# A change to a kernel

A Trainium2 kernel in raw Bass. Each change is traced through the code before it is run; then its result is given, and at the end why.

## The inputs

From the reference program:

~~~python
D_MODEL = 2048
BATCH = 1
SEQ = 256
DEPTH = 1
GRID_W = 64
CTX_LEN = 256
F32 = jnp.float32
N_BRANCH = 4
RMS_EPS = 1e-6
CONV_DIM = 512
CONV_WIDTH = 31
LN_EPS = 1e-5
SSD_HEADS = 12
SSD_HEAD_DIM = 64
SSD_DIM = SSD_HEADS * SSD_HEAD_DIM
SSD_GROUPS = 4
SSD_STATE = 128
SSD_CONV = 5
SSD_CHUNK = 128
SSD_XBC = SSD_DIM + 2 * SSD_GROUPS * SSD_STATE
SSD_IN = SSD_DIM + SSD_XBC + 2 * SSD_HEADS
FOURIER_GROUPS = 4
FOURIER_GROUP_DIM = 128
FOURIER_DIM = FOURIER_GROUPS * FOURIER_GROUP_DIM
RWKV_HEADS = 8
RWKV_HEAD_DIM = 64
RWKV_DIM = RWKV_HEADS * RWKV_HEAD_DIM
DECAY_LORA = 64
ICL_LORA = 64
GATE_LORA = 128
GN_EPS = 64e-5
RWKV_IN = 3 * RWKV_DIM + 2 * DECAY_LORA + ICL_LORA + GATE_LORA
RWKV_OFFSETS = [RWKV_DIM, 2 * RWKV_DIM, 3 * RWKV_DIM, 3 * RWKV_DIM + DECAY_LORA, 3 * RWKV_DIM + 2 * DECAY_LORA, 3 * RWKV_DIM + 2 * DECAY_LORA + ICL_LORA]
REC_IN = SSD_IN + RWKV_IN
IN_DIM = REC_IN + 2 * CONV_DIM + FOURIER_DIM + N_BRANCH * D_MODEL
D_FF = 4 * D_MODEL
def setup_inputs(seed=0):
    out = dict(first_inputs(seed))
    for name, value in second_inputs(seed + 1).items():
        if name != "x":
            out[name + "_2"] = value
    return out
def setup_inputs(seed=0):
    import zlib
    import numpy as np
    out = dict(_drawn_inputs(seed))
    spreads = {}
    factors = {'rwkv_k_k': 3.94,
     'b_ada_2': 8.0,
     'g_mix_2': 7.969,
     'b_f_2': 3.07,
     'pool_scale_2': 8.0,
     'lru_conv_b_2': 200.0,
     'lru_wa_2': 6.148,
     'lru_ba_2': 200.0,
     'lru_bi_2': 200.0,
     'lru_lambda_2': 2.819,
     'g_ffn_2': 7.356,
     'ffn_conv_b_2': 53.02}
    for name, (base, spread) in spreads.items():
        noise = np.random.default_rng([zlib.crc32(name.encode()), seed]).standard_normal(out[name].shape)
        drawn = base * np.exp(spread * noise) if base else spread * noise
        out[name] = __import__('jax').numpy.asarray(drawn.astype(out[name].dtype))
    for name, factor in factors.items():
        out[name] = (out[name] * factor).astype(out[name].dtype)
    return out
~~~

## The kernel

This version passes the check below. Parts that the changes do not touch are left out, as marked.

~~~python
from contextlib import ExitStack
import numpy as np
import concourse.bass as bass
from concourse import mybir
ALU = mybir.AluOpType
ACT = mybir.ActivationFunctionType
AX = mybir.AxisListType
F32 = mybir.dt.float32
F32R = mybir.dt.float32r
P = 128
D = 2048
T = 256
KT = D // P
TT = T // P
GRID_W = 64
ROWS = T // GRID_W
CONV, CONV_TAPS = 512, 31
SSD_H, SSD_P, SSD_G, SSD_N, SSD_TAPS = 12, 64, 4, 128, 5
# ... lines 19 to 21 left out
RW_H, RW_N, RW_DIM = 8, 64, 512
# ... lines 23 to 26 left out
FFT = 512
# ... lines 28 to 38 left out
CT = CONV // P
ST = SSD_DIM // P
FT = FFT // P
RT = RW_DIM // P
XT_TILES = SSD_XBC // P
SLOTS = 4
G_SLOTS = 2
UNIT = KT * P
# ... lines 47 to 49 left out
    out, at = {}, 0
# ... lines 51 to 112 left out
        self.eng, self.sem, self.n = eng, sem, 0
# ... lines 114 to 119 left out
class Banks:
    def __init__(self, full, free):
        self.full, self.free, self.used = full, free, [0] * len(full)
    def take(self, bank, n=1):
        first = self.used[bank]
        self.used[bank] += n
        return bank, first
def branch_kernel(nc, x_t, ctx_t, vecs, consts, smalls, smalls2, c_rows, mod_u, mod_r, ada_r, conv_u, ssd_u, rw_u, gate_u, bo_u, wo_u,
                  mlp_u, in2_u, out2_u, ffn_u, down2_u, out_t):
    ctx = ExitStack()
    with ctx:
        def sb(name, shape):
            return ctx.enter_context(nc.sbuf_tensor(name, shape, F32))
        def sem(name):
            return ctx.enter_context(nc.semaphore(name))
# ... lines 135 to 144 left out
        rows_buf, c_row = rows4[:, 0:G_SLOTS, :], rows4[:, G_SLOTS:, :]
        g_acc = sb("g_acc", [P, G_SLOTS])
        csT = sb("csT", [P, KT, 2])
        modT = sb("modT", [P, 32, 2])
        modx = sb("modx", [P, 64])
        adaT = sb("adaT", [P, 96])
# ... lines 151 to 153 left out
        ps = ctx.enter_context(nc.psum_tensor("ps", [P, 8, 512], F32))
# ... lines 155 to 157 left out
        def vec(name, a=0, b=None):
            o, n = VECS[name]
            return V[:, o + a:o + (n if b is None else b)]
        def eps(i):
            return kc("eps", i, i + 1)
        def w(at, n, **kw):
            v = work[:, at:at + n]
            assert at + n <= WORK, (at, n, WORK)
            if kw:
                names = list(kw)
                v = v.rearrange("p (" + " ".join(names) + " z) -> p " + " ".join(names) + " z", **kw)
            return v
# ... lines 170 to 175 left out
        w_ready = [sem(f"w_ready{s}") for s in range(SLOTS)]
        w_used = sem("w_used")
        bk = Banks([sem(f"bank_full{b}") for b in range(8)], [sem(f"bank_free{b}") for b in range(8)])
# ... lines 179 to 183 left out
        def full(eng, use):
            eng.wait_ge(bk.full[use[0]], use[1] + 1)
        def emptied(use, ins):
            ins.then_inc(bk.free[use[0]], 1)
        def evacuated(eng, use):
            eng.wait_ge(bk.free[use[0]], use[1] + 1)
        def acquire(pe, use, it=None, k=0):
            if it is not None:
                pe.wait_ge(bk.free[use[0]], it * k + use[1])
            elif use[1] > 0:
                pe.wait_ge(bk.free[use[0]], use[1])
        def unit_done(eng, u, it=0, k=0):
            eng.wait_ge(w_used, u + 1 + (it * k if k else 0))
        units = [0]
        def segment(n):
            at = units[0]
            units[0] += n
            return at
        def slot(n):
            return ring[:, n % SLOTS, :]
        def fetch(sp, src, at, n, size=UNIT):
# ... lines 205 to 210 left out
            first = 0
            if at < SLOTS:
                for j in range(SLOTS):
                    one(j, None, False)
                first = SLOTS
            if n - first >= 8:
                rounds = (n - first) // 4
# ... lines 218 to 223 left out
        def unit_ready(pe, u, it=0):
            pe.wait_ge(w_ready[u % SLOTS], 16 * (u // SLOTS + 1) + 16 * it)
        def wtile(u, kt):
            return slot(u)[:, kt * P:(kt + 1) * P]
# ... lines 228 to 238 left out
        ADA0 = 64
# ... lines 240 to 270 left out
        def column(dve, dst, bias, row, tile, k, it=None, step=0):
            j = tile % G_SLOTS
            off = it * step if it is not None else 0
            dve.wait_ge(rows_ready[j], off * 16 // G_SLOTS + 16 * (tile // G_SLOTS + 1) if it is None else
                        it * (16 * step // G_SLOTS) + 16 * (tile // G_SLOTS + 1))
            dve.wait_ge(col_done, off + tile + 1)
            dve.tensor_tensor_reduce(rows_buf[:, j, :], rows_buf[:, j, :], c_row[:, row, :], 1.0, 0.0, ALU.mult, ALU.add,
                                     g_acc[:, j:j + 1]).then_inc(row_free, 1)
            dve.wait_ge(row_free, off + tile + G_SLOTS + 1)
            dve.tensor_tensor(dst[:, bass.ds(off + k, 1)], g_acc[:, j:j + 1], bias[:, bass.ds(off + k, 1)], ALU.add).then_inc(col_done, 1)
# ... lines 281 to 285 left out
        class Mod:
            def sync(sp):
                fetch(sp, mod_u, seg_mod0, 32)
# ... lines 289 to 295 left out
            def vector(dve, own):
                dve.sem_inc(row_free, G_SLOTS)
                dve.sem_inc(col_done, G_SLOTS)
# ... lines 299 to 313 left out
        mods0, coef0 = sem("mods0"), sem("coef0")
        sq_done, h_scaled, h_ready = sem("sq_done"), sem("h_scaled"), sem("h_ready")
# ... lines 316 to 318 left out
        class Norm0:
            def scalar(act, own):
# ... lines 321 to 328 left out
                for b in range(BLOCKS // 2, BLOCKS):
                    mod_rows_out(act, b)
                    if b == BLOCKS - 3:
                        act.dma_start(smallw, smalls).then_inc(smalls_in, 16)
                        for n in range(2):
                            act.dma_start(c_row[:, n, :], c_rows[n:n + 1, :].to_broadcast([P, D])).then_inc(c_row_in, 16)
# ... lines 335 to 339 left out
                act.activation(rows_buf[:, :, :], c_row[:, :, :], ACT.Sigmoid).then_inc(c_row_sig, 1)
# ... lines 341 to 351 left out
            def vector(dve, own):
# ... lines 353 to 355 left out
                for b in range(BLOCKS):
# ... lines 357 to 362 left out
                    if b >= BLOCKS // 2:
                        dve.sem_inc(mods0, 1)
# ... lines 365 to 374 left out
                dve.tensor_tensor(c_row[:, :, :], c_row[:, :, :], rows_buf[:, :, :], ALU.mult).then_inc(c_row_silu, 1)
        def shift_block(act, b):
            act.wait_ge(mods0, b + 1 - BLOCKS // 2)
            act.wait_ge(h_scaled, 8 * (b - BLOCKS // 2 + 1))
            for c in range(2):
                for kt in range(block_tile(b), block_tile(b) + 4):
                    act.activation(hT[:, kt, c * T:(c + 1) * T], hT[:, kt, c * T:(c + 1) * T], ACT.Identity,
                                   bias=modT[:, kt, c:c + 1]).then_inc(h_ready, 1)
        def gemm_pair(pe, u, rhs, outs, uses, it=None, k=0, step=0):
            for o in range(2):
# ... lines 385 to 389 left out
                mm.then_inc(w_used, 1)
        def main_rhs(kt):
            return hT[:, kt, 0:T]
# ... lines 393 to 404 left out
        c1 = C0 + 2 * CT * T + CT * ROWS * SEG
# ... lines 406 to 408 left out
        cacc = w(c2, CT * T, a=CT)
# ... lines 410 to 416 stand in the diff
        use_mu = bk.take(7)
        use_var = bk.take(7)
        def bc(v, n):
            return v.unsqueeze(1).to_broadcast([P, n, v.shape[-1]])
        def flat(v):
            return v.rearrange("p a t -> p (a t)")
        class ConvFft:
            def sync(sp):
                fetch(sp, conv_u, seg_cf, 12)
            def tensor(pe, own):
# ... lines 427 to 436 left out
                for g in range(FT):
# ... lines 438 to 445 left out
                                           kc("dft_l", at, at + T), start=i + l == 0, stop=i + l == TT)
# ... lines 447 to 453 stand in the diff
                    mm = pe.matmul(ps[:, 7, 0:T], kc("ones"), src[:, t, :], start=t == 0, stop=t == CT - 1)
                mm.then_inc(bk.full[7], 1)
            def scalar(act, own):
                for n in range(6):
                    unit_done(act, seg_cf + 2 * n + 1)
# ... lines 459 to 466 left out
                    emptied(use_f2[h], act.activation(flat(fftT[:, 2 * h:2 * h + 2, :]), ps[:, 3 + h, :], ACT.Copy))
# ... lines 468 to 478 stand in the diff
            def vector(dve, own):
# ... lines 480 to 489 left out
                for k in range(CONV_TAPS):
                    for t in range(CT):
                        src = cbuf[:, t, :, k:k + GRID_W]
                        dst = cacc[:, t, :].rearrange("p (r z) -> p r z", r=ROWS)
                        tap = vec("conv_w", k * CT + t, k * CT + t + 1)
                        own.settle(CT - 1)
                        if k == 0:
                            ins = dve.tensor_scalar(dst, src, tap, vec("conv_b", t, t + 1), ALU.mult, ALU.add)
# ... lines 498 to 517 stand in the diff
        zT = w(S0, ST * T, a=ST)
# ... lines 519 to 542 left out
        pad_zero, pad_in, conv5, silu5, a_ready, sp_abs, sp_e, sp_u, sp_ln, dt_done = (sem(n) for n in (
            "pad_zero", "pad_in", "conv5", "silu5", "a_ready", "sp_abs", "sp_e", "sp_u", "sp_ln", "dt_done"))
        exps_ready, a_neg = sem("exps_ready"), sem("a_neg")
# ... lines 546 to 550 left out
            def sync(sp):
                fetch(sp, ssd_u, seg_ssd, 20)
# ... lines 553 to 712 left out
        def heads_bc(col, n=SSD_P):
            return col.unsqueeze(2).to_broadcast([P, col.shape[-1], n])
# ... lines 715 to 729 left out
        class SsdScan:
# ... lines 731 to 805 left out
            def vector(dve, own):
# ... lines 807 to 811 left out
                for n in range(3):
# ... lines 813 to 820 left out
                    for d in range(2):
                        a = ORDER[d][n][0]
                        first = (0, 1)[d]
# ... lines 824 to 841 left out
                for a in range(TT):
# ... lines 843 to 881 left out
                    dve.sem_inc(y_ready, 1)
# ... lines 883 to 889 left out
                    dve.sem_inc(yz_ready, 1)
# ... lines 891 to 895 left out
        R0 = W0
# ... lines 897 to 929 left out
        rpad_zero, rpad_in, shifted, lora_ready, al_ready, gl_ready, kk_raw, kk_sq, kk_ready, rk_ready, prep_ready = (sem(n) for n in (
# ... lines 931 to 941 left out
        class RwIn:
            def sync(sp):
                fetch(sp, rw_u, seg_rw, 14)
            def tensor(pe, own):
# ... lines 946 to 961 left out
                for j in range(RT):
# ... lines 963 to 965 left out
# ... lines 966 to 975 stand in the diff
# ... lines 976 to 980 left out
            def scalar(act, own):
# ... lines 982 to 1006 left out
                act.activation(gl_r, gl_r, ACT.Sigmoid).then_inc(gl_ready, 1)
# ... lines 1008 to 1028 left out
            def vector(dve, own):
# ... lines 1030 to 1032 left out
                dve.sem_inc(rpad_zero, 1)
# ... lines 1034 to 1060 left out
                dve.sem_inc(al_ready, 1)
                for j in range(RT):
                    own.step(dve.tensor_scalar(kkT(j), kT[:, j, :].rearrange("p (c t) -> p c t", c=2), vec("k_k", j, j + 1), None, ALU.mult))
                    own.settle()
                    dve.sem_inc(kk_raw, 1)
# ... lines 1066 to 1074 left out
                for j in range(RT):
                    rt = (rt_r, t1_r)[j % 2]
# ... lines 1077 to 1079 left out
                    dve.tensor_tensor(kkT(j), kkT(j), rt.rearrange("p (c t) -> p c t", c=2), ALU.mult).then_inc(kk_ready, 1)
# ... lines 1081 to 1088 left out
                dve.sem_inc(prep_ready, 1)
        CH = T // RW_C
        UN, UC = 4 * P, 4 * RW_C
        def d_mem(d):
# ... lines 1093 to 1098 left out
            return e, [w(free + T + n * T, TT * P, a=TT) for n in range(2)], w(G0 + 2048, CH * RW_N, a=CH)
        BIG_AT = (0, UN, UN + UC, UN + 2 * UC, UN + 3 * UC)
        BIG_N = 2 * UN + 3 * UC
        assert G0 + 2304 + 2 * BIG_N <= WORK - SMALL_N + SMALLS["w2"][0]
# ... lines 1103 to 1108 stand in the diff
        rounds = []
        next_z = [aux() for _ in range(2)]
        for r, (j, half) in enumerate(ROUNDS):
# ... lines 1112 to 1159 left out
            return v.rearrange("p (b i s) -> p b i s", i=2, s=s)[:, :, 1 if second else 0, :]
# ... lines 1161 to 1166 stand in the diff
                    j, half = ROUNDS[r]
                    for d in range(2):
                        use = rounds[r]["z"][d]
                        acquire(pe, use)
# ... lines 1171 to 1176 stand in the diff
                    def v_of(h, a, rows=slice(0, P)):
                        return v_tok[rows, half * TT + a, j * P + h * RW_N:j * P + (h + 1) * RW_N]
# ... lines 1179 to 1195 left out
                    def half_squares(use, left, right, s, flip):
                        acquire(pe, use)
                        for i, (d, a) in enumerate(UNITS):
                            for odd in range(2):
                                rows = hrows(odd)
# ... lines 1201 to 1206 stand in the diff
                    products(u["m"], 0, 1)
                    for d in range(2):
# ... lines 1209 to 1211 left out
                        for a in range(TT):
# ... lines 1213 to 1218 stand in the diff
                            pe.wait_ge(rsem["q_ready"][h], 5 * r + n + 1)
                            if n == 0:
                                pe.wait_ge(rsem["t_init"][h], 2 * r + 2)
                            else:
# ... lines 1223 to 1234 stand in the diff
                        mm = pe.transpose(ps[:, use[0], blk4(i)], MEM[d][0][0][:, blk4(a)], kc("ident"))
# ... lines 1236 to 1243 left out
                    for h in range(2):
# ... lines 1245 to 1247 left out
                        for i, (d, a) in enumerate(UNITS):
                            for odd in range(2):
# ... lines 1250 to 1260 stand in the diff
                    for odd in range(2):
                        acquire(pe, u["du"][odd])
                    quarters = [(h, odd) for h in range(2) for odd in range(2)]
                    for i, (d, a) in enumerate(UNITS):
# ... lines 1265 to 1278 left out
                    if not half:
# ... lines 1280 to 1293 left out
                        for a in range(TT):
                            for h in range(2):
                                nta, rb, _, rk, _ = BIG[h]
                                for d in range(2):
# ... lines 1298 to 1301 left out
                                    for odd in range(2):
                                        rows = hrows(odd)
# ... lines 1304 to 1312 stand in the diff
                            i = TT * d + c // 2
# ... lines 1314 to 1339 left out
            def scalar(act, own):
                act.wait_ge(col_done, G_SLOTS + ADA0)
# ... lines 1342 to 1357 left out
                for r, (j, half) in enumerate(ROUNDS):
                    u = rounds[r]
                    if r:
                        last = rounds[r - 1]
# ... lines 1362 to 1378 left out
                    for n, (x, tx, xt) in enumerate(u["lev"]):
                        for h in range(2):
                            full(act, x[h])
# ... lines 1382 to 1387 stand in the diff
                        rhs = BIG[h][4].rearrange("p (u n) -> p u n", u=4)
                        emptied(use, act.activation(rhs[:, :, RW_N:], ps[:, use[0], 0:4 * RW_N].rearrange("p (u n) -> p u n", u=4), ACT.Copy))
# ... lines 1390 to 1399 left out
            def vector(dve, own):
                def decay_sums(r):
                    for d in range(2):
# ... lines 1403 to 1409 left out
                        dve.tensor_tensor(gate, total, gate, ALU.subtract).then_inc(rsem["dec_sum"][d], 1)
                decay_sums(0)
                for r, (j, half) in enumerate(ROUNDS):
                    u = rounds[r]
                    if half:
                        for d in range(2):
                            own.step(dve.memset(MEM[d][2][:, 0, :], 0.0))
                            own.settle()
                            dve.sem_inc(rsem["s_zero"][d], 1)
# ... lines 1419 to 1506 left out
            def gpsimd(pool, own):
                pool.wait_ge(consts_in, 16)
                for r, (j, half) in enumerate(ROUNDS):
# ... lines 1510 to 1520 left out
                    for n, s in enumerate(LEVELS[2:]):
                        for h in range(2):
# ... lines 1523 to 1536 stand in the diff
                    acquire(pe, use)
# ... lines 1538 to 1540 left out
            def vector_sums(dve, own):
# ... lines 1542 to 1545 left out
                y3 = y_tok.rearrange("p a (h n) -> p (a h) n", n=RW_N)
                sq3 = gsq.rearrange("p a (h n) -> p (a h) n", n=RW_N)
                s, m, v, rt = (gn[:, i].rearrange("p a h -> p (a h)") for i in range(4))
                own.step(dve.tensor_reduce(s, y3, AX.X, ALU.add))
                own.settle()
                own.step(dve.tensor_scalar(m, s, 1.0 / RW_N, None, ALU.mult))
                own.settle()
                own.step(dve.tensor_tensor(y3, y3, heads_bc(m, RW_N), ALU.subtract))
# ... lines 1554 to 1567 stand in the diff
                    own.step(dve.tensor_tensor(yT[:, j, :], yT[:, j, :], bonusT[:, j, :], ALU.add))
                    own.settle()
                    dve.tensor_tensor(rwT[:, j, :].rearrange("p (r w) -> p w r", r=ROWS), yT[:, j, :].rearrange("p (w r) -> p w r", r=ROWS),
# ... lines 1571 to 1577 stand in the diff
                    a, q = n // 2, n % 2
                    full(act, use_gt[n])
                    emptied(use_gt[n], act.activation(yT[:, 2 * q:2 * q + 2, blk4(a)],
                                                      ps[:, use_gt[n][0], 0:2 * P].rearrange("p (i t) -> p i t", i=2), ACT.Copy))
                for n in range(2 * TT):
                    evacuated(act, use_gt[n])
# ... lines 1584 to 1592 stand in the diff
        M0 = W0 + BO_K * 2 * P + 8 * T
# ... lines 1594 to 1609 stand in the diff
            if u % SLOTS == 2:
                return w_high[:, 2, :]
            if u % SLOTS == 3:
                return work_parts[:, H0:H0 + UNIT]
            i = u % SLOTS
            if u < seg_merge + SLOTS:
                return work_parts[:, M0 + i * UNIT:M0 + (i + 1) * UNIT]
            half = KT // 2
            return xT_parts[:, i * half:(i + 1) * half, :].rearrange("p k t -> p (k t)")
# ... lines 1619 to 1642 stand in the diff
                                    pe.wait_ge(h_split, kt // 4 + 1)
                                columns = slice(kt * P, (kt + 1) * P)
                                high, low = unit_high(u)[:, columns], ring_parts[:, u % SLOTS, columns]
                                out = ps[:, use[0], o * T:(o + 1) * T]
                                pe.matmul(out, high, h_high[:, kt, :], start=kt == 0, stop=False)
# ... lines 1648 to 1663 stand in the diff
                            for kt in range(kts):
                                mm = pe.matmul(ps[:, 3 + b, o * T:(o + 1) * T], bo_buf[:, at + kt, o * P:(o + 1) * P], src[:, kt, :],
# ... lines 1666 to 1668 left out
            def scalar(act, own):
                for h in range(2):
                    evacuated(act, rounds[-1]["y"][h])
                round_unit(act, seg_merge)
                for n in range(0, KT, 4):
                    act.activation(h_high[:, n:n + 4, :], hT[:, n:n + 4, 0:T], ACT.Copy).then_inc(h_hi, 1)
# ... lines 1675 to 1702 stand in the diff
                for n in range(1, AHEAD_DVE):
                    rest_unit(dve, seg_merge + n)
# ... lines 1705 to 1725 stand in the diff
                        evacuated(dve, (3 + b, use_bo[b][1] + p))
                    g = gates.rearrange("p b (o t) -> p b o t", o=2)
# ... lines 1728 to 1731 left out
                    dve.tensor_tensor(m_pairs[:, p], g[:, 0], g[:, 3], ALU.add).then_inc(merged, 1)
# ... lines 1733 to 1736 left out
                dve.wait_ge(col_done, G_SLOTS + ADA0 + MERGE_ROWS)
# ... lines 1738 to 1742 left out
        c2_moved, late_ready, late_free, late_done = (sem(n) for n in ("c2_moved", "late_ready", "late_free", "late_done"))
# ... lines 1744 to 1755 left out
            dve.tensor_tensor(adaT[:, bass.ds(q * step + (MERGE_ROWS + n), 1)], acc, vec("ada_b")[:, bass.ds(q * step + (MERGE_ROWS + n), 1)], ALU.add)\
                .then_inc(late_done, 1)
        merge_sum = sem("merge_sum")
        gn1, gsc2, gn3 = coef[:, 2 * KT:3 * KT], coef[:, 3 * KT:4 * KT], coef[:, 4 * KT:5 * KT]
        rtn = w(WORK - T, T)
        nsq, nrs, nadd, hsc, hrd = (sem(n) for n in ("norm_squares", "norm_root", "x_added", "h2_scaled", "h2_ready"))
        norms, squares_done = [0], [0]
        NPAIR = KT // 2
        class Rms:
# ... lines 1765 to 1772 left out
            def tensor(self, pe):
                acquire(pe, self.use)
                for kt in range(KT):
                    if kt % self.step == 0:
                        pe.wait_ge(nsq, self.first + kt // self.step + 1)
# ... lines 1778 to 1814 left out
        hi_done, w_split, x_split = sem("hi_done"), sem("w_split"), sem("x_split")
        AHEAD_ACT, AHEAD_DVE = 3, 2
        def round_unit(act, u, off=0, size=UNIT):
            act.wait_ge(w_ready[u % SLOTS], 16 * (u // SLOTS + 1) + off * (16 // SLOTS))
            act.activation(unit_high(u)[:, 0:size], slot(u)[:, 0:size], ACT.Copy).then_inc(hi_done, 1)
        def rest_unit(dve, u, off=0, size=UNIT):
            dve.wait_ge(hi_done, off + (u - SPLIT0 + 1))
            dve.tensor_tensor(ring_parts[:, u % SLOTS, 0:size], slot(u)[:, 0:size], unit_high(u)[:, 0:size].bitcast(F32), ALU.subtract)\
                .then_inc(w_split, 1)
        def split_x(dve, own, x, high, low):
            for n in range(0, KT, 4):
                own.step(dve.tensor_copy(high[:, n:n + 4, :], x[:, n:n + 4, :]))
                own.settle()
                dve.tensor_tensor(low[:, n:n + 4, :], x[:, n:n + 4, :], high[:, n:n + 4, :].bitcast(F32), ALU.subtract).then_inc(x_split, 4)
        def unit_products(pe, u, use, x, off=0, it=None, k=0, kts=KT, split=None, ready=None):
# ... lines 1830 to 1875 left out
            def sync(sp):
                fetch(sp, wo_u, seg_wo, KT)
                sp.wait_ge(merged, PAIRS2)
                sp.dma_start(smallw2, smalls2).then_inc(smalls2_in, 16)
# ... lines 1880 to 1924 left out
            def sync(sp):
                fetch(sp, mlp_u, seg_mlp, QUARTERS * 2 * KT)
# ... lines 1927 to 1990 left out
            def sync(sp):
                fetch(sp, in2_u, seg_in2, 36)
# ... lines 1993 to 2300 left out
        y3 = w(0, KT * T, a=KT)
# ... lines 2302 to 2321 left out
        class Ffn2:
            def sync(sp):
                fetch(sp, out2_u, seg_out2, KT)
                first = 0
                for n, tiles in enumerate(PARTS2):
                    fetch(sp, ffn_u[2 * first:2 * (first + tiles)], seg_ffn[n], 2 * tiles)
                    fetch(sp, down2_u[KT * n:KT * (n + 1)], seg_dn[n], KT, size=tiles * P)
                    first += tiles
                for n in range(0, KT, 4):
                    sp.wait_ge(out_done, n + 4)
                    sp.dma_start(out_t[:, n:n + 4, :], y3[:, n:n + 4, :]).then_inc(x_in, 16)
                sp.wait_ge(x_in, 32 + KT // 4 * 16)
# ... lines 2334 to 2351 left out
            def scalar(act, own):
# ... lines 2353 to 2359 left out
                first = 0
                for n, tiles in enumerate(PARTS2):
# ... lines 2362 to 2379 left out
                    act.wait_ge(gmul, first + tiles)
# ... lines 2381 to 2389 left out
            def vector(dve, own):
# ... lines 2391 to 2401 left out
                for kt in range(KT):
                    dve.scalar_tensor_tensor(xT[:, kt, :], y3[:, kt, :], adaT[:, 2 * KT + kt:2 * KT + kt + 1], xT[:, kt, :], ALU.mult, ALU.add).then_inc(nadd, 1)
                own.step(dve.memset(gpad.rearrange("p r t -> p (r t)"), 0.0))
                own.settle()
                dve.sem_inc(gpad_zero, 1)
# ... lines 2407 to 2409 left out
                dve.sem_inc(gact, 2)
                dve.wait_ge(nadd, 3 * KT)
                own.settle()
                first = 0
                for n, tiles in enumerate(PARTS2):
                    def multiply(at, r):
                        dve.wait_ge(gsilu, at + 1)
                        dve.wait_ge(bk.free[1], at - first + (use_ffn[n][1][1] + 1))
# ... lines 2418 to 2467 left out
                for kt in range(KT):
                    dve.scalar_tensor_tensor(xT[:, kt, :], y4[:, kt, :], adaT[:, 5 * KT + kt:5 * KT + kt + 1], xT[:, kt, :], ALU.mult, ALU.add).then_inc(nadd, 1)
                rms_x4.vector(dve)
                for kt in range(KT):
                    dve.scalar_tensor_tensor(y3[:, kt, :], xT[:, kt, :], vec("final_g", kt, kt + 1), rtn, ALU.mult, ALU.mult).then_inc(out_done, 1)
        with nc.Block() as block:
            @block.sync
            def _(sp):
                Mod.sync(sp)
# ... lines 2477 to 2482 stand in the diff
                In2.sync(sp)
# ... lines 2484 to 2557 left out
def lay_out(i):
# ... lines 2559 to 2592 left out
    w_in = i["w_in"][0]
# ... lines 2594 to 2596 left out
    gt = ff + FFT
# ... lines 2598 to 2600 left out
        at, n = SMALLS[name]
        smalls[0:a.shape[0], at:at + n] = a
    w_in2 = i["w_in_2"][0]
    fcol = POOL + 3 * ATTN
# ... lines 2605 to 2611 stand in the diff
    down2 = np.zeros((len(PARTS2) * KT, P, UNIT), np.float32)
    first = 0
    for n, tiles in enumerate(PARTS2):
        down2[n * KT:(n + 1) * KT, :, 0:tiles * P] = by_units(i["w_ffn_down_2"][0][first * P:(first + tiles) * P])
        first += tiles
    return dict(
# ... lines 2618 to 2623 left out
        gate_u=by_units(gates), bo_u=by_units(bo, 2 * P), wo_u=by_units(i["w_o"][0]), mlp_u=mlp,
# ... lines 2625 to 2637 left out
~~~

## The check

Each version is built for the chip and then run in the instruction-level simulator with its race detector on. The run must end, and the outputs must be finite and agree with the reference within bounds. A version can fail by a data race, a semaphore race, a deadlock, NaN or inf, wrong values, a read of memory that it has not written, or a refusal by the build. The simulator fills memory that was never written with NaN and refuses most reads of bytes that still belong to an earlier tile. The race detector takes semaphore waits and drains, with what follows from them, as order. Queue order serves between TensorE's matmuls and transposes, except in the row-tile case below; on another engine it does not order a compute instruction's write after an earlier compute instruction's read, whatever the distance. It also counts as data races, when nothing orders them, two engines on one PSUM bank and 32-partition quadrant, reads included; two matmuls from different row tiles of one tiling mode into one bank and quadrant; and two Pool instructions in which different Q7 cores both read or both write the same 16 partitions, the cores being counted from each operand's start partition. A wait on an engine's compute instruction covers its earlier compute instructions. Most reads of SBUF or PSUM bytes last written under another tensor's name are refused, padding included.

## Change 1, to the kernel above

~~~diff
--- before.py
+++ after.py
@@ -410,7 +410,8 @@
         csq = w(c2 + CT * T, CT * T, a=CT)
         cmu = w(c2 + 2 * CT * T, T)
         crs = w(c2 + 2 * CT * T + T, T)
-        conv_sum, conv_cent, conv_sq, conv_norm = (sem(n) for n in ("conv_sum", "conv_cent", "conv_sq", "conv_norm"))
+        conv_steps, conv_sq = sem("conv_steps"), sem("conv_sq")
+        CONV_SUM, CONV_CENT, CONV_NORM = 1, 2, 3
         conv_ready = sem("conv_ready")
         use_f1 = [bk.take(3 + g) for g in range(FT)]
         use_f2 = [bk.take(3 + g) for g in range(2)]
@@ -447,7 +448,7 @@
                     if g % 2:
                         mm.then_inc(bk.full[b], 1)
             def tensor_norm(pe, n):
-                s, src, use = ((conv_sum, cacc, use_mu), (conv_sq, csq, use_var))[n]
+                s, src, use = ((conv_steps, cacc, use_mu), (conv_sq, csq, use_var))[n]
                 pe.wait_ge(s, 1)
                 acquire(pe, use)
                 for t in range(CT):
@@ -468,11 +469,11 @@
             def scalar_norm(act, own):
                 full(act, use_mu)
                 emptied(use_mu, act.activation(cmu, ps[:, 7, 0:T], ACT.Copy, scale=1.0 / CONV))
-                act.wait_ge(conv_cent, 1)
+                act.wait_ge(conv_steps, CONV_CENT)
                 act.activation(flat(csq), flat(cacc), ACT.Square).then_inc(conv_sq, 1)
                 full(act, use_var)
                 emptied(use_var, act.activation(crs, ps[:, 7, 0:T], ACT.Sqrt, bias=eps(EPS_LN), scale=1.0 / CONV))
-                act.wait_ge(conv_norm, 1)
+                act.wait_ge(conv_steps, CONV_NORM)
                 for t in range(CT):
                     act.activation(convT[:, t, :], cacc[:, t, :], ACT.Silu, bias=vec("conv_ln_b", t, t + 1),
                                    scale=vec("conv_ln_g", t, t + 1)).then_inc(conv_ready, 1)
@@ -498,20 +499,20 @@
                         else:
                             ins = dve.scalar_tensor_tensor(dst, src, tap, dst, ALU.mult, ALU.add)
                         if k == CONV_TAPS - 1 and t == CT - 1:
-                            ins.then_inc(conv_sum, 1)
+                            ins.then_inc(conv_steps, 1)
                         else:
                             own.step(ins)
                     if k % 3 == 2:
                         first_columns(dve, 1)
             def vector_norm(dve, own):
                 evacuated(dve, use_mu)
-                dve.wait_ge(conv_sum, 1)
-                dve.tensor_tensor(cacc, cacc, bc(cmu, CT), ALU.subtract).then_inc(conv_cent, 1)
+                dve.wait_ge(conv_steps, CONV_SUM)
+                dve.tensor_tensor(cacc, cacc, bc(cmu, CT), ALU.subtract).then_inc(conv_steps, 1)
                 evacuated(dve, use_var)
                 own.step(dve.reciprocal(crs, crs))
                 own.settle()
                 dve.wait_ge(conv_sq, 1)
-                dve.tensor_tensor(cacc, cacc, bc(crs, CT), ALU.mult).then_inc(conv_norm, 1)
+                dve.tensor_tensor(cacc, cacc, bc(crs, CT), ALU.mult).then_inc(conv_steps, 1)
         H2 = 2 * SSD_H
         NT = 2 * TT
         S0 = W0
@@ -966,10 +967,12 @@
                     mm = pe.matmul(ps[:, use[0], j % 2 * T:(j % 2 + 1) * T], small("g2")[:, j * P:(j + 1) * P], gl_r, start=True, stop=True)
                     if j % 2:
                         mm.then_inc(bk.full[use[0]], 1)
+                fill(pe, 12)
                 for j in range(RT):
                     pe.wait_ge(kk_sq, j + 1)
                     acquire(pe, use_kk[j])
                     pe.matmul(ps[:, use_kk[j][0], :], kc("blk"), sq_r[:, j % 2, :], start=True, stop=True).then_inc(bk.full[use_kk[j][0]], 1)
+                fill(pe, 12)
                 for j in range(RT):
                     use = use_bonus[j // 2]
                     if j % 2 == 0:
@@ -1103,6 +1106,42 @@
         MEM = [d_mem(d) for d in range(2)]
         BIG = [[w(G0 + 2304 + h * BIG_N + at, UN if n in (0, 4) else UC) for n, at in enumerate(BIG_AT)] for h in range(2)]
         ROUNDS = [(j, half) for j in range(RT) for half in (1, 0)]
+        PAIRS2 = KT // 2
+        FILLS = 2 * PAIRS2
+        FILL_PREP, FILL_ROUND, FILL_EARLY = 48, 56, 44
+        seg_fill = segment(2 * FILLS)
+        use_fill = [bk.take((k + 2) % 3) for k in range(FILLS)]
+        fill_gate, fill_stored = sem("fill_gate"), sem("fill_stored")
+        STAGES = 4
+        gate_kept = nc.dram_tensor("gate_kept", (FILLS, P, 2 * T), F32, kind="Internal").ap()
+        fills_read = [0]
+        def stage(k):
+            return rows_buf[:, 0, k % STAGES * 2 * T:(k % STAGES + 1) * 2 * T]
+        def fill(pe, n):
+            for i in range(fills_read[0], min(fills_read[0] + n, FILLS * 2 * KT)):
+                k, o, kt = i // (2 * KT), i // KT % 2, i % KT
+                u = seg_fill + 2 * k + o
+                if kt == 0:
+                    unit_ready(pe, u)
+                    if o == 0:
+                        acquire(pe, use_fill[k])
+                mm = pe.matmul(ps[:, use_fill[k][0], o * T:(o + 1) * T], wtile(u, kt), main_rhs(kt), start=kt == 0, stop=kt == KT - 1)
+                if kt == KT - 1:
+                    mm.then_inc(w_used, 1)
+            fills_read[0] += n
+        def fills_by(r):
+            return min(FILLS - 1, (FILL_PREP + FILL_ROUND * r + FILL_EARLY) // (2 * KT)) if r >= 0 else 0
+        def fill_gates(act, first, last):
+            for k in range(first, last):
+                unit_done(act, seg_fill + 2 * k + 1)
+                if k >= STAGES:
+                    act.wait_ge(fill_stored, 16 * (k - STAGES + 1))
+                emptied(use_fill[k], act.activation(stage(k), ps[:, use_fill[k][0], :], ACT.Sigmoid))
+                evacuated(act, use_fill[k])
+                act.sem_inc(fill_gate, 1)
+        def keep_gate(sp, k):
+            sp.wait_ge(fill_gate, k + 1)
+            sp.dma_start(gate_kept[k], stage(k)).then_inc(fill_stored, 16)
         rsem = {n: [sem(f"{n}{d}") for d in range(2)] for n in ("dec_sum", "dec_exp", "w_exp", "abkr", "r_ready", "t_init", "q_ready", "s_zero")}
         def dec_mem(n, d):
             return c_row[:, 0, (2 * n + d) * T:(2 * n + d + 1) * T]
@@ -1161,6 +1200,14 @@
         def dir_cols(v, d):
             return v[:, d * TT * RW_C:(d + 1) * TT * RW_C]
         class RwScan:
+            def sync(sp):
+                for k in range(FILLS):
+                    for o in range(2):
+                        u = seg_fill + 2 * k + o
+                        sp.wait_ge(w_used, u - SLOTS + 1)
+                        sp.dma_start(slot(u), gate_u[u - seg_fill]).then_inc(w_ready[u % SLOTS], 16)
+                    if k >= 3:
+                        keep_gate(sp, k - 3)
             def tensor(pe, own):
                 pe.wait_ge(lora_ready, 1)
                 def decays(r):
@@ -1171,6 +1218,7 @@
                         pe.matmul(ps[:, use[0], 0:T], small("w2")[d * LORA:(d + 1) * LORA, j * P:(j + 1) * P],
                                   lora_t[d * LORA:(d + 1) * LORA, half * T:(half + 1) * T], start=True, stop=True).then_inc(bk.full[use[0]], 1)
                 decays(0)
+                fill(pe, 24)
                 pe.wait_ge(prep_ready, 1)
                 for r, (j, half) in enumerate(ROUNDS):
                     u = rounds[r]
@@ -1201,6 +1249,7 @@
                                 mm = pe.matmul(half_blocks(ps[rows, use[0], blk(i)], s, d != flip), left[rows, blk(i)],
                                                half_blocks(right[rows, blk(i)], s, d != flip), start=True, stop=True)
                         mm.then_inc(bk.full[use[0]], 1)
+                    fill(pe, 9)
                     for d in range(2):
                         pe.wait_ge(rsem["abkr"][d], r + 1)
                     products(u["mt"], 1, 0)
@@ -1213,6 +1262,7 @@
                             pe.transpose(ps[:, use[0], blk4(a)], B[:, blk4(a)], kc("ident"))
                             mm = pe.transpose(ps[:, use[0], blk4(2 + a)], Kd[:, blk4(a)], kc("ident"))
                         mm.then_inc(bk.full[use[0]], 1)
+                    fill(pe, 5)
                     for n, (x, tx, xt) in enumerate(u["lev"]):
                         for h in range(2):
                             MT, Tm, Tt, X, Q = BIG[h]
@@ -1223,12 +1273,14 @@
                                 evacuated(pe, u["lev"][n - 1][1][h])
                                 evacuated(pe, u["lev"][n - 1][2][h])
                             squares(x[h], Q, Tm)
+                        fill(pe, 3)
                         for h in range(2):
                             MT, Tm, Tt, X, Q = BIG[h]
                             evacuated(pe, x[h])
                             if tx[h] is not None:
                                 half_squares(tx[h], Tt, X, LEVELS[n + 1], 0)
                             half_squares(xt[h], X, Tt, LEVELS[n + 1], 1)
+                        fill(pe, 3)
                     use = u["at"]
                     acquire(pe, use)
                     for i, (d, a) in enumerate(UNITS):
@@ -1250,11 +1302,13 @@
                                 rows = hrows(odd)
                                 mm = pe.matmul(ps[rows, use[0], blk(i)], BIG[h][0][rows, blk(i)], v_of(h, a, rows), start=True, stop=True)
                         mm.then_inc(bk.full[use[0]], 1)
+                    fill(pe, 3)
                     evacuated(pe, u["at"])
                     for h in range(2):
                         evacuated(pe, u["nv"][h])
                         evacuated(pe, u["lev"][-1][2][h])
                         squares(u["tav"][h], BIG[h][2], BIG[h][4], P)
+                    fill(pe, 3)
                     for n in range(2):
                         evacuated(pe, u["tav"][n])
                         evacuated(pe, u["bt"][n])
@@ -1304,9 +1358,12 @@
                                         mm = pe.matmul(ps[rows, use[0], blk(2 * a + h)], rb[rows, blk(i)], nta[rows, i * P + RW_N:(i + 1) * P],
                                                        start=False, stop=d == 1)
                         mm.then_inc(bk.full[use[0]], 1)
+                    fill(pe, 3)
                     for odd in range(2):
                         evacuated(pe, u["du"][odd])
                     for n in range(len(u["s"])):
+                        if 0 < n < 3:
+                            fill(pe, 3 - n)
                         for d in range(2):
                             st = MEM[d][2]
                             c = chunks(d)[n]
@@ -1382,6 +1439,7 @@
                             emptied(x[h], act.activation(BIG[h][3], compact(x[h]), ACT.Copy))
                     if r + 1 < len(ROUNDS):
                         decay_gates(r + 1)
+                    fill_gates(act, fills_by(r - 1), fills_by(r))
                     for h in range(2):
                         use = u["nv"][h]
                         full(act, use)
@@ -1523,14 +1581,13 @@
                             full(pool, u["lev"][n][0][h])
                             pool.tensor_tensor(da(BIG[h][4][:, 0:UC]), da(BIG[h][0][:, 0:UC]), mask_da(f"lev{s}_"), ALU.mult).then_inc(rsem["q_ready"][h], 1)
         use_gt = [aux() for _ in range(2 * TT)]
-        GN0 = R0 + 2048
-        gn = w(GN0, 4 * TT * RW_H).rearrange("p (i a h) -> p i a h", i=4, a=TT)
-        gsq = w(GN0 + 64, TT * RW_DIM, a=TT)
-        yT = w(GN0 + 64 + TT * RW_DIM, RT * T, a=RT)
-        gn_sq, gn_rt, gn_y, yt_aff, rw_ready = (sem(n) for n in ("gn_sq", "gn_rt", "gn_y", "yt_aff", "rw_ready"))
+        gn = modT[:, :, :].rearrange("p (i a) h -> p i (a h)", i=4).rearrange("p i (a h) -> p i a h", a=TT)
+        gsq = rows_buf[:, 1, 0:TT * RW_DIM].rearrange("p (a n) -> p a n", a=TT)
+        yT = rows_buf[:, 1, TT * RW_DIM:].rearrange("p (a t) -> p a t", a=RT)
+        gn_steps, gn_rt, yt_aff, rw_ready = (sem(n) for n in ("gn_steps", "gn_rt", "yt_aff", "rw_ready"))
         class RwOut:
             def tensor(pe, own):
-                pe.wait_ge(gn_y, 1)
+                pe.wait_ge(gn_steps, 2)
                 for n in range(2 * TT):
                     a, q = n // 2, n % 2
                     use = use_gt[n]
@@ -1554,14 +1611,14 @@
                 own.settle()
                 own.step(dve.tensor_tensor(sq3, y3, y3, ALU.mult))
                 own.settle()
-                dve.tensor_reduce(v, sq3, AX.X, ALU.add).then_inc(gn_sq, 1)
+                dve.tensor_reduce(v, sq3, AX.X, ALU.add).then_inc(gn_steps, 1)
             def vector_scaled(dve, own):
                 y3 = y_tok.rearrange("p a (h n) -> p (a h) n", n=RW_N)
                 rt = gn[:, 3].rearrange("p a h -> p (a h)")
                 dve.wait_ge(gn_rt, 1)
                 own.step(dve.reciprocal(rt, rt))
                 own.settle()
-                dve.tensor_tensor(y3, y3, heads_bc(rt, RW_N), ALU.mult).then_inc(gn_y, 1)
+                dve.tensor_tensor(y3, y3, heads_bc(rt, RW_N), ALU.mult).then_inc(gn_steps, 1)
             def vector_out(dve, own):
                 for j in range(RT):
                     dve.wait_ge(yt_aff, j + 1)
@@ -1571,7 +1628,7 @@
                                       gT[:, j, :].rearrange("p (w r) -> p w r", r=ROWS), ALU.mult).then_inc(rw_ready, 1)
             def scalar_root(act, own):
                 v, rt = (gn[:, i].rearrange("p a h -> p (a h)") for i in (2, 3))
-                act.wait_ge(gn_sq, 1)
+                act.wait_ge(gn_steps, 1)
                 act.activation(rt, v, ACT.Sqrt, bias=eps(EPS_GN), scale=1.0 / RW_N).then_inc(gn_rt, 1)
             def scalar_out(act, own):
                 for n in range(2 * TT):
@@ -1584,9 +1641,8 @@
                 for j in range(RT):
                     act.activation(yT[:, j, :], yT[:, j, :], ACT.Identity, bias=vec("rln_b", j, j + 1), scale=vec("rln_g", j, j + 1))\
                         .then_inc(yt_aff, 1)
-        PAIRS2 = KT // 2
-        seg_merge = segment(8 * PAIRS2)
-        MERGE_END = seg_merge + 8 * PAIRS2
+        seg_merge = segment(4 * PAIRS2)
+        MERGE_END = seg_merge + 4 * PAIRS2
         MERGE_ROWS = 4 * PAIRS2
         bo_buf = w(W0, BO_K * 2 * P, k=BO_K)
         gates = w(W0 + BO_K * 2 * P, 8 * T, b=4)
@@ -1594,16 +1650,19 @@
         m_all = w(M0, KT * T, a=KT)
         H0 = M0 + KT * T
         assert H0 + UNIT <= WORK
-        use_gate = [bk.take(b, 2 * PAIRS2) for b in range(2)]
+        use_gate = [bk.take(b, PAIRS2) for b in range(2)]
         use_bo = [bk.take(3 + b, PAIRS2) for b in range(4)]
         bo_ready = sem("bo_ready")
         merged = sem("merged")
         BRANCHES = ((convT, CT), (ssdT, ST), (fftT, FT), (rwT, RT))
         h_hi, h_split, x_again = sem("h_hi"), sem("h_split"), sem("x_again")
-        def merge_unit(p, b, o=0):
-            return seg_merge + 8 * p + 2 * b + o
-        def gate_use(p, b):
-            return b % 2, use_gate[b % 2][1] + 2 * p + b // 2
+        GATED = (1, 3)
+        KEPT = (0, 2)
+        kept_in = sem("kept_in")
+        def merge_unit(p, n, o=0):
+            return seg_merge + 4 * p + 2 * n + o
+        def gate_use(p, n):
+            return n, use_gate[n][1] + p
         def unit_high(u):
             if u >= MERGE_END:
                 return w_high[:, u % SLOTS, :]
@@ -1619,24 +1678,36 @@
         class Merge:
             def sync(sp):
                 for p in range(PAIRS2):
-                    for b in range(4):
+                    for n in range(2):
                         for o in range(2):
-                            u = merge_unit(p, b, o)
+                            u = merge_unit(p, n, o)
                             sp.wait_ge(w_used, u - SLOTS + 1)
-                            sp.dma_start(slot(u), gate_u[u - seg_merge]).then_inc(w_ready[u % SLOTS], 16)
-                        if b == 1:
-                            if p:
-                                sp.wait_ge(bk.full[6], use_bo[3][1] + p)
-                            else:
-                                sp.wait_ge(rw_ready, RT)
-                            sp.dma_start(bo_buf.rearrange("p k n -> p (k n)"), bo_u[p]).then_inc(bo_ready, 16)
+                            sp.dma_start(slot(u), gate_u[u - seg_fill]).then_inc(w_ready[u % SLOTS], 16)
+                        if p == 0 and n == 0:
+                            keep_gate(sp, FILLS - 3)
+                            keep_gate(sp, FILLS - 2)
+                    if p == 0:
+                        keep_gate(sp, FILLS - 1)
+                    if p:
+                        sp.wait_ge(bk.full[6], use_bo[3][1] + p)
+                    else:
+                        for h in range(2):
+                            full(sp, rounds[-1]["y"][h])
+                    sp.dma_start(bo_buf.rearrange("p k n -> p (k n)"), bo_u[p]).then_inc(bo_ready, 16)
+                    if p:
+                        sp.wait_ge(merged, p)
+                    else:
+                        sp.wait_ge(fill_stored, 16 * FILLS)
+                    for n, b in enumerate(KEPT):
+                        sp.dma_start(gates[:, b, :], gate_kept[2 * p + n]).then_inc(kept_in, 16)
             def tensor(pe, own):
+                fill(pe, 2 * FILLS * KT - fills_read[0])
                 for p in range(PAIRS2):
-                    for b in range(4):
-                        use = gate_use(p, b)
+                    for n in range(2):
+                        use = gate_use(p, n)
                         acquire(pe, use)
                         for o in range(2):
-                            u = merge_unit(p, b, o)
+                            u = merge_unit(p, n, o)
                             pe.wait_ge(w_split, u - SPLIT0 + 1)
                             for kt in range(KT):
                                 if u == seg_merge and kt % 4 == 0:
@@ -1648,16 +1719,17 @@
                                 pe.matmul(out, high, h_low[:, kt, :], start=False, stop=False)
                                 mm = pe.matmul(out, low, h_high[:, kt, :], start=False, stop=kt == KT - 1)
                             mm.then_inc(w_used, 1)
-                        if p == 0 and b == 0:
+                        if p == 0 and n == 0:
                             RwOut.tensor(pe, own)
                     if p == 0:
                         pe.wait_ge(conv_ready, CT)
                         evacuated(pe, use_f2[1])
                         pe.wait_ge(ssd_ready, ST)
-                        pe.wait_ge(rw_ready, RT)
                     pe.wait_ge(bo_ready, p * 16 + 16)
                     at = 0
                     for b, (src, kts) in enumerate(BRANCHES):
+                        if p == 0 and b == 3:
+                            pe.wait_ge(rw_ready, RT)
                         use = (3 + b, use_bo[b][1] + p)
                         acquire(pe, use)
                         for o in range(2):
@@ -1675,28 +1747,32 @@
                 for n in range(1, AHEAD_ACT):
                     round_unit(act, seg_merge + n)
                 RwOut.scalar_root(act, own)
+                fill_gates(act, FILLS - 1, FILLS)
                 for p in range(PAIRS2):
                     act.wait_ge(merged, p)
-                    for b in range(4):
+                    for n, b in enumerate(GATED):
                         for o in range(2):
-                            u = merge_unit(p, b, o)
+                            u = merge_unit(p, n, o)
                             if u == seg_merge + 1:
                                 continue
                             if u + AHEAD_ACT < MERGE_END:
                                 round_unit(act, u + AHEAD_ACT)
-                        unit_done(act, merge_unit(p, b, 1))
-                        emptied(gate_use(p, b), act.activation(gates[:, b, :], ps[:, b % 2, :], ACT.Sigmoid))
-                        if p == 0 and b == 0:
+                        unit_done(act, merge_unit(p, n, 1))
+                        emptied(gate_use(p, n), act.activation(gates[:, b, :], ps[:, n, :], ACT.Sigmoid))
+                        if p == 0 and n == 0:
                             RwOut.scalar_out(act, own)
                             act.wait_ge(rw_ready, RT)
                             round_unit(act, seg_merge + 1 + AHEAD_ACT)
             def gpsimd(pool, own):
+                pool.wait_ge(fill_stored, 16 * FILLS)
+                pool.wait_ge(rw_ready, RT)
                 fetch_rows(pool, ada_r, ADA0, MERGE_ROWS)
                 pool.wait_ge(w_used, MERGE_END)
                 pool.dma_start(xT[:, :, :], x_t).then_inc(x_again, 16)
             def vector(dve, own):
                 RwOut.vector_sums(dve, own)
                 rest_unit(dve, seg_merge)
+                unit_done(dve, seg_merge - 1)
                 for n in range(0, KT, 4):
                     dve.wait_ge(h_hi, n // 4 + 1)
                     dve.tensor_tensor(h_low[:, n:n + 4, :], hT[:, n:n + 4, 0:T], h_high[:, n:n + 4, :].bitcast(F32), ALU.subtract).then_inc(h_split, 1)
@@ -1705,21 +1781,21 @@
                 RwOut.vector_scaled(dve, own)
                 m_pairs = m_all.rearrange("p (j o) t -> p j o t", o=2)
                 for p in range(PAIRS2):
-                    for b in range(4):
-                        for o in range(2):
-                            u = merge_unit(p, b, o) + AHEAD_DVE
-                            if u == seg_merge + 1 + AHEAD_ACT:
-                                RwOut.vector_out(dve, own)
-                            if u < MERGE_END:
-                                rest_unit(dve, u)
-                            if o == 0:
-                                i = 4 * p + b
-                                column(dve, adaT, vec("ada_b"), 1, ADA0 + i, i)
+                    for n in range(4):
+                        u = seg_merge + 4 * p + n + AHEAD_DVE
+                        if u == seg_merge + 1 + AHEAD_ACT:
+                            RwOut.vector_out(dve, own)
+                        if u < MERGE_END:
+                            rest_unit(dve, u)
+                        at = 4 * p + n
+                        for i in (at,) if p else () if n < 2 else (2 * n - 4, 2 * n - 3):
+                            column(dve, adaT, vec("ada_b"), 1, ADA0 + i, i)
+                    dve.wait_ge(kept_in, 32 * p + 32)
+                    for n in range(2):
+                        evacuated(dve, gate_use(p, n))
                     for b in range(4):
                         use = (3 + b, use_bo[b][1] + p)
                         full(dve, use)
-                        if b < 2:
-                            evacuated(dve, gate_use(p, 2 + b))
                         g = gates[:, b, :]
                         emptied(use, dve.tensor_tensor(g, g, ps[:, 3 + b, :], ALU.mult))
                     for b in range(4):
@@ -2477,6 +2553,7 @@
                 ConvFft.sync(sp)
                 SsdIn.sync(sp)
                 RwIn.sync(sp)
+                RwScan.sync(sp)
                 Merge.sync(sp)
                 Mix.sync(sp)
                 Mlp.sync(sp)
@@ -2605,7 +2682,8 @@
     smalls2 = np.concatenate([k_major(np.pad(w_in2[:, fcol:fcol + AH], ((0, 0), (0, 32 - AH))))] + [
         np.ascontiguousarray(i[k][0].transpose(1, 0, 2).reshape(P, -1)) for k in ("pool_w_2", "lru_wa_2", "lru_wi_2")], 1)
     bo = np.concatenate([i[k][0] for k in ("conv_out", "ssd_out", "fourier_out", "rwkv_out")], 0)
-    gates = w_in[:, gt:].reshape(D, 4, KT // 2, 2 * P).transpose(0, 2, 1, 3).reshape(D, -1)
+    gates = w_in[:, gt:].reshape(D, 4, KT // 2, 2 * P)
+    gates = np.concatenate([gates[:, n::2].transpose(0, 2, 1, 3).reshape(D, -1) for n in range(2)], 1)
     ffn = np.stack([i["w_ffn_gate_2"][0].reshape(D, KF2, P), i["w_ffn_up_2"][0].reshape(D, KF2, P)], 2).reshape(D, -1)
     up, down = i["mlp_up"][0], i["mlp_down"][0]
     mlp = np.concatenate([u for q in range(0, D_FF, D) for u in (by_units(up[:, q:q + D]), by_units(down[q:q + D]))], 0)
~~~

### Trace

1. Hunks in order.
 - Conv norm: `conv_sum`, `conv_cent` and `conv_norm` become the counter `conv_steps`.
 - RwIn.tensor: two `fill(pe, 12)` calls.
 - New block: `seg_fill` (32 units), `use_fill` on banks 2,0,1,…, `fill_gate`, `fill_stored`, DRAM `gate_kept`, and four stages in `rows_buf[:, 0]`.
 - RwScan: a `sync` method, fills on PE, `fill_gates` on ACT.
 - RwOut: `gn` moves to `modT`; `gsq` and `yT` move to `rows_buf[:, 1]`; `gn_steps` replaces `gn_sq` and `gn_y`.
 - Merge: half the units, kept gates loaded by DMA with `kept_in`, an earlier `bo_buf` load, new column order, Pool waits.
 - Block: `RwScan.sync(sp)`. Host: `gates` reordered.

2. `conv_steps`. DVE alone increments it. The first increment is on the last tap, the second after `evacuated(dve, use_mu)` and its own wait for 1, the third after `conv_sq`. PE waits for 1, ACT for 2 and then 3. `conv_sq` is raised only after ACT's wait for 2, and the second increment needs a bank 7 sum that follows PE's wait for 1. No later increment can stand in for an earlier one. `gn_steps` goes 1, then 2 after `gn_rt`, with the same result.

3. Shapes. `stage(k)` is 2*T = 512 wide, so four stages take 2048 = D, row 0 exactly. `gsq` takes 2*512 = 1024 and `yT` takes 4*256 = 1024, so row 1 exactly. `gn` needs 4*2*8 = 64 and `modT` holds 32*2 = 64; each i gets 8*2 = 16, which splits into a=2, h=8. All fit.

4. Does the fill budget agree with PE's calls? RwIn gives 24, and `fill(pe, 24)` brings 48 = FILL_PREP. With five levels, as `5 * r + n + 1` indicates, a round gives 9+5+5*6 = 44 = FILL_EARLY, then 3+3+3+2+1 = 12, so 56. Eight rounds end at 496; Merge.tensor issues the remaining 16 of 512.

5. Can ACT and PE block each other over banks? ACT in round r takes gates below (92+56r)//32: 2, 4, 6, 8, 9, 11, 13, 15, all issued by PE before the level loop ends. PE needs gate k-3 emptied to start fill k. Fill 3 starts at matmul 96, in round 0 after the levels; gate 0 was emptied at ACT's round 0 point, which needs only 64. Fill 6 starts at 192 in round 2 and needs gate 3, from round 1. Fill 14 starts at 448 in round 7 and needs gate 11, from round 6. Fill 15 at 480 needs gate 12, also round 6. No cycle here. The definition of `aux()` and the RwIn takes are left out, so sharing of banks 0 to 2 with them cannot be checked.

6. SP in RwScan: fill k's units come after `keep_gate(sp, k - 4)`, which needs gate k-4, earlier than the k-3 that PE already requires. In Merge, `keep_gate` of 13 and 14 needs `fill_gate` at 15, reached in round 7. Gate 15 is raised by `fill_gates(act, FILLS - 1, FILLS)` before ACT's pair loop. This closes.

7. What orders reuse of a stage? ACT writes `stage(k)` after

 `act.wait_ge(fill_stored, 16 * (k - STAGES + 1))`

 and SP stores with

 `sp.dma_start(gate_kept[k], stage(k)).then_inc(fill_stored, 16)`.

 At k=4 ACT waits for 16 and means store 0. SP issues store 0 at iteration 3, store 1 at iteration 4 and store 2 at iteration 5. Store 1 needs `fill_gate` ≥ 2 and `w_used` through fill 2. Store 2 needs `fill_gate` ≥ 3 and fill 3 used. None of these needs store 0 to have landed.

8. Is anything between stores 0 and 1 a completion wait? SP's lines in the loop are `sp.wait_ge(w_used, ...)`, the weight DMA and `keep_gate`, whose wait is on `fill_gate`. ACT's first wait on `fill_stored` is at k=4, in round 2, after gates 1 to 3 have already been raised. So stores 0, 1 and 2 may all be outstanding when ACT waits for 16. The Trainium skill's DMA page says a semaphore counts independent engine completions, that DMAs on one issuing engine do not complete in FIFO order, and that two in flight sharing one semaphore let the wait for the first pass on increments of the second; it asks for one semaphore per in-flight slot.

9. A middle trip: at k=8 ACT waits for 80, meaning stores 0 to 4. Store 5 is issued once gate 5 is raised and fill 6 used. Both can precede gate 8. Again 80 can be reached by some of store 5's increments with store 4 short. Then ACT would overwrite `stage(8)` = `stage(4)` while store 4 still reads it. Long rounds separate the stores in time, but time is no order. The kernel's other rings, `w_ready[u % SLOTS]` and `rows_ready[j]`, use a semaphore per slot; `fill_stored` does not.

10. The other waits on `fill_stored` are for 16*FILLS = 256, the whole total, which only all stores can meet. `kept_in` has two DMAs per pair and a wait for 32p+32; the next pair's DMAs wait for `merged` p, behind DVE's wait. `bo_ready` has one load at a time, gated by `bk.full[6]`. These close.

11. Merge order. ACT skips rounding unit seg+4 until `rw_ready`; DVE at n=2 reaches seg+4, runs `vector_out`, then waits `hi_done`. Columns at p=0 are 0,1 at n=2 and 2,3 at n=3, after `vector_out`; later pairs give 4p+n, up to 31. Pool fetches rows only after 256 on `fill_stored` and `rw_ready` RT, so stages and `yT` are finished. At pair p, SP fetches units before waiting `merged` p, and ACT had already passed `merged` p-1 when it needs them. No cycle.

12. Host order: `gates[:, n::2]` puts branches 0,2 first as (pair, branch), matching `gate_kept[2 * p + n]` with KEPT = (0, 2). Branches 1,3 follow from unit 32, matching `gate_u[u - seg_fill]` and GATED.

13. Early loads into `bo_buf` and `gates` precede `rw_ready`. The moved `gn`, `gsq` and `yT` clear R0+2048 to R0+4160; the places of `y_tok`, `gT` and `bonusT` are left out, so this stays open. DVE's `unit_done(dve, seg_merge - 1)` holds the `h_low` writes behind the last fill's reads of `hT`.

14. Weighing: the counts, banks and unit order printed close. What remains on the printed lines is `fill_stored`: one semaphore over several outstanding stores with partial-count waits, so different increments can meet ACT's wait at k=4 first. It depends on no unseen line, and the stage overwrite is its consequence. The open layout question in step 13 ranks below it. The forecast is a semaphore race at ACT's wait on `fill_stored`.

Verdict before the run: it fails with a semaphore race (chance of passing: 30 in 100).

### Result

The version passed the check. It also gave the right result on a Trainium2 chip.

## Why change 1 passed

A near version deadlocked:

~~~text
DeadlockException: Deadlock detected!
simulate(): machine quiescent with 40 timeline(s) still parked — deadlock:
  core 0 I-13367: parked on SemWait { wait: SyncWait { sync_type: semaphore, id: 104, ant_name: Some("w_used"), wait_mode: sem_ge_imm, wait_value: Some(110), wait_reg: None }, receive_overhead_ns: 4 }
  core 0 I-17229: parked on SemWait { wait: SyncWait { sync_type: semaphore, id: 104, ant_name: Some("w_used"), wait_mode: sem_ge_imm, wait_value: Some(110), wait_reg: None }, receive_overhead_ns: 11 }
[cut]
~~~

From that version to this one:

~~~diff
--- before.py
+++ after.py
@@ -1702,4 +1702,5 @@
                         sp.dma_start(gates[:, b, :], gate_kept[2 * p + n]).then_inc(kept_in, 16)
             def tensor(pe, own):
+                fill(pe, 2 * FILLS * KT - fills_read[0])
                 for p in range(PAIRS2):
                     for n in range(2):
@@ -1787,6 +1788,7 @@
                         if u < MERGE_END:
                             rest_unit(dve, u)
-                        i = 4 * p + n
-                        column(dve, adaT, vec("ada_b"), 1, ADA0 + i, i)
+                        at = 4 * p + n
+                        for i in (at,) if p else () if n < 2 else (2 * n - 4, 2 * n - 3):
+                            column(dve, adaT, vec("ada_b"), 1, ADA0 + i, i)
                     dve.wait_ge(kept_in, 32 * p + 32)
                     for n in range(2):
~~~

The change spreads 32 fill units over PE's earlier work. The place that could break most easily is its end: RwIn and RwScan issue 24 + 24 + 8*56 = 496 of the 512 matmuls. `fill(pe, 2 * FILLS * KT - fills_read[0])` issues the last 16, the whole second unit of fill 15. With 32 + 12 + 20 + 14 = 78 printed units before it, `seg_fill` covers units 78 to 109, so `w_used` reaches 110 only then.

The near version lacks that line and parks waits for 110. The message does not name the lines; likely they are ACT's `unit_done(act, seg_fill + 2 * k + 1)` for gate 15 and DVE's `unit_done(dve, seg_merge - 1)`. SP's wait for the fourth merge unit has the same value. PE cannot raise it, because its first merge products need `h_split`, which DVE signals after its wait.

The second hunk prevents another cycle, not reached in that run: column 0 at n=0 would wait for rows that Pool fetches after `rw_ready`, which DVE raises in `vector_out` at n=2. The rule, from the code, is that a wait needs its increment issued ahead of anything that depends on the wait.

The trace in hindsight. Steps 8, 9 and 14 went wrong. Step 8 reads `fill_stored` by the skill's rule for two DMAs in flight on one semaphore, and step 14 turns that into a forecast that the check must report. The printed lines do leave store 1 free to be issued before store 0 has landed, but they do not leave store 0 outstanding at ACT's wait. `fill_gates` runs `unit_done(act, seg_fill + 2 * k + 1)` before `act.wait_ge(fill_stored, 16 * (k - STAGES + 1))`, so PE has used fill k's units and its `unit_ready` has seen their loads complete. As step 6 says, SP issues those loads after store k-4. By the same DMA page, an engine's semaphore increment lands only after every earlier write from that engine, and a load and a store of 128 partitions each use all 16 engines, so store k-4 has landed by then. The pass agrees with this order; the run does not show how the checker derived it.

What was not checked is the wait that stands just before the one on `fill_stored`. Step 8's statement that store 0 may be outstanding when ACT waits for 16 is false, and so is step 9's that store 4 may be short at k=8. The passing version still counts several stores on one semaphore; the loads of fill k supply the order.

Step 4 counted the missing 16 matmuls and step 11 the column order, both correctly, but step 14 gave them no weight as the risky places.

To carry over. When matmuls are spread through other stages as fillers, sum every call against the total and find the line that issues the remainder before the first wait for the final count. When a producer is made to wait for a later event, check that its consumer's first use moves behind that event.
